# A change to a kernel

A Trainium2 kernel in raw Bass. Each change is traced through the code before it is run; then its result is given, and at the end why.

## The inputs

From the reference program:

~~~python
D_MODEL = 1024
BATCH = 1
SEQ = 256
DEPTH = 2
MIX_W = D_MODEL // 4
N_BRANCH = 4
CHUNK = 64
EPS = 1e-6
ROPE_BASE = 10000.0
CONV_K = 4
RET_HEADS = 4
RET_DK = MIX_W // RET_HEADS
RET_DV = MIX_W // RET_HEADS
SSD_HEADS = 4
SSD_P = MIX_W // SSD_HEADS
SSD_N = 128
SSD_GROUPS = 2
SSD_CONV_CH = MIX_W + 2 * SSD_GROUPS * SSD_N
GLA_HEADS = 4
GLA_DK = MIX_W // (2 * GLA_HEADS)
GLA_DV = MIX_W // GLA_HEADS
GLA_RANK = 16
GLA_TAU = 16.0
ML_HEADS = 4
ML_DK = MIX_W // ML_HEADS
ML_DV = MIX_W // ML_HEADS
D_FF = 2816
N_EXPERTS = 8
TOP_K = 2
EXPERT_FF = 2816
IN_SIZES = (
    MIX_W, MIX_W, MIX_W, MIX_W,
    MIX_W, SSD_CONV_CH, SSD_HEADS,
    GLA_HEADS * GLA_DK, GLA_HEADS * GLA_DK, MIX_W, MIX_W, GLA_RANK,
    2 * MIX_W, MIX_W, MIX_W, ML_HEADS, ML_HEADS,
    N_BRANCH * D_MODEL,
)
IN_COLS = sum(IN_SIZES)
MIX_WIDTH = D_MODEL
ATTN_WIDTH = MIX_WIDTH // 2
POOL_WIDTH = MIX_WIDTH - ATTN_WIDTH
HEAD_DIM = 64
N_HEADS = ATTN_WIDTH // HEAD_DIM
N_KV_HEADS = 2
def setup_inputs(seed=0):
    out = dict(first_inputs(seed))
    for name, value in second_inputs(seed + 1).items():
        if name != "x":
            out[name + "_2"] = value
    return out
def setup_inputs(seed=0):
    import zlib
    import numpy as np
    out = dict(_drawn_inputs(seed))
    spreads = {}
    factors = {'ret_norm_g': 7.205,
     'ssd_conv_b': 3.326,
     'ssd_norm_g': 4.197,
     'gla_b_alpha': 3.688,
     'gla_norm_g': 4.197,
     'ml_conv_b': 4.495,
     'ml_b_i': 64.0,
     'ml_norm_g': 8.0,
     'ffn_norm_g': 2.792,
     'b_in_2': 4.612,
     'g_pre_mix_2': 3.868,
     'g_post_mix_2': 4.072,
     'g_pre_ffn_2': 3.47,
     'g_post_ffn_2': 4.366}
    for name, (base, spread) in spreads.items():
        noise = np.random.default_rng([zlib.crc32(name.encode()), seed]).standard_normal(out[name].shape)
        drawn = base * np.exp(spread * noise) if base else spread * noise
        out[name] = jnp.asarray(drawn.astype(out[name].dtype))
    for name, factor in factors.items():
        out[name] = (out[name] * factor).astype(out[name].dtype)
    return out
~~~

## The kernel

This version passes the check below. Parts that the changes do not touch are left out, as marked.

~~~python
from contextlib import ExitStack
import numpy as np
import concourse.bass as bass
from concourse import mybir
F32 = mybir.dt.float32
I32 = mybir.dt.int32
U8 = mybir.dt.uint8
F32R = mybir.dt.float32r
ALU = mybir.AluOpType
ACT = mybir.ActivationFunctionType
AXX = mybir.AxisListType.X
P = 128
T = 256
NT = T // P
# ... lines 15 to 17 left out
MIX = D // 4
NB = 4
NH = 4
HD = MIX // NH
# ... lines 22 to 26 left out
BANK = 512
# ... lines 28 to 35 left out
QH, KVH = 8, 2
# ... lines 37 to 39 left out
COLS = {}
# ... lines 41 to 46 left out
PIECE = 2048
# ... lines 48 to 55 left out
class Board:
# ... lines 57 to 60 left out
    def sem(self, name):
# ... lines 62 to 68 left out
class Engine:
# ... lines 70 to 74 left out
    def wait_ge(self, *names):
        for name in names:
            if name is None or self.board.joined(name):
                continue
            key = self.board.found(name)
            if self.split_piece is not None and not self.splitting:
                self.reach = max(self.reach, self.board.need.get(key, 0))
                self.split()
            if self.idle and key not in self.board.at:
                continue
            self.past(*self.board.at[key])
# ... lines 86 to 95 left out
    def past(self, sem, value):
        if self.passed.get(sem, 0) < value:
            self.passed[sem] = value
            self.unit.wait_ge(self.board.sem(sem), value)
    def own(self):
        if self.last is not None:
            self.past(*self.last)
    def then_inc(self, instruction, *names, sem=None, by=1):
        part = "" if sem else self.board.part
        sem = sem or part + self.done
        self.counts[sem] = self.counts.get(sem, 0) + by
        instruction.then_inc(self.board.sem(sem), by)
        for name in names:
            value = sem, self.counts[sem]
            assert self.board.at.setdefault((part, name), value) == value, (part, name)
            self.board.need[part, name] = max(self.reach, self.board.need.get((part, name), 0))
        if by == 1:
            self.last = (sem, self.counts[sem])
        return instruction
    def bank(self, name):
        return self.board.bank_of[self.board.part, name]
# ... lines 117 to 121 left out
class Tensor(Engine):
# ... lines 123 to 126 left out
    def take(self, name, ring="all"):
        rings = {"all": range(7), "modulation": range(7, 8), "low": range(4), "high": range(4, 8), "pair": range(2), "middle": range(2, 6),
                 "top": range(6, 8), "spare": range(4, 7)}
        i = self.turn.get(ring, 0)
        self.turn[ring] = i + 1
        b = rings[ring][i % len(rings[ring])]
        if b in self.held:
            self.wait_ge(("free", self.held[b]))
        self.held[b] = name
        self.board.bank_of[self.board.part, name] = self.banks[b]
        return self.banks[b]
    def look_ahead(self):
        pieces, first = self.board.in_ring, (self.unread or [self.taken])[0]
        here, oldest = bisect_left(pieces, self.taken), bisect_left(pieces, first)
        behind = pieces[here:min(here + self.ahead, oldest + NSPLIT)]
        self.reach = max([self.reach] + [p + 1 for p in behind if p < first + NRAW])
    def then_inc(self, instruction, *names, **how):
        for name in names:
            if name[0] == "read" and name[1] in self.unread:
                self.unread.remove(name[1])
                self.look_ahead()
        return super().then_inc(instruction, *names, **how)
# ... lines 149 to 153 left out
def program(nc, a, out):
    with ExitStack() as ctx:
        def sb(stage, name, n, dt=F32):
            return stage.enter_context(nc.sbuf_tensor(name, [P, n], dt))[:, :]
        tok3 = lambda ap: ap.rearrange("p (t n) -> p t n", t=NT)
        heads = lambda ap: ap.rearrange("p (t h n) -> p t h n", t=NT, h=NH)
        tiles = lambda ap: ap.rearrange("p (c t) -> p c t", t=T)
        rep = lambda ap, n: ap.unsqueeze(1).broadcast_to([P, n, ap.shape[-1]])
# ... lines 162 to 177 left out
        bank8 = ctx.enter_context(nc.psum_tensor("bank", [P, 8 * BANK], F32))
# ... lines 179 to 187 left out
        def const(name):
            o, n = CONST[name]
            return cst[:, o:o + n]
        def col(name, l, i=0, n=1, rows=P):
            o = COLUMN[(name, l)] + i
            return cols[0:rows, o:o + n]
# ... lines 194 to 244 left out
        fg = sb(stage, "final_gain", D)
        inner = ExitStack()
        hf32 = sb(inner, "router_tokens", KD * T)
        idx = inner.enter_context(nc.sbuf_tensor("idx", [P, NT * NE], mybir.dt.uint32))
# ... lines 249 to 252 left out
        pick, put = sb(way, "pick", NT * NE * P, F32R), sb(way, "put", NE * T, F32R)
        pick4 = pick.rearrange("p (t e n) -> p t e n", t=NT, e=NE)
        put3 = put.rearrange("p (e t) -> p e t", e=NE)
        gathered = [tuple(sb(way, f"slots_{z}{i}", KD * 2 * P, F32R).rearrange("p (k n) -> p k n", k=KD)
                          for z in ("hi", "lo")) for i in range(2)]
        out_hi, out_lo = sb(way, "outputs_hi", D, F32R), sb(way, "outputs_lo", D, F32R)
        ff_mem["sparse"] = ff_memory(way, "moe_sparse", 1)
        way.close()
        inner.close()
        xhi, xlo = tok3(hThi), tok3(hTlo)
        router3 = tiles(hf32)
        mod = sb(stage, "mod", MOD)
        m3 = mod.rearrange("p (s d) -> p s d", s=6)
        attention = ExitStack()
        tables_in = sb(attention, "attention_tables", a["poolm"].shape[1])
        poolm, rot2 = tables_in[:, 0:4 * SC], tables_in[:, 4 * SC:4 * SC + P]
# ... lines 269 to 278 stand in the diff
        attended = [both_attended[:, half_of(i)] for i in range(2)]
        by_head = lambda ap: ap.rearrange("p (h n) -> p h n", h=QH)
# ... lines 281 to 287 stand in the diff
        inner.close()
        inner = ExitStack()
        beside = sb(inner, "hi_beside", PIECE, F32R), sb(inner, "lo_beside", PIECE, F32R)
        inner.close()
        attention.close()
        stage.close()
        def chunk_rows(w, k0, nk, c0, n):
            return w[k0 * P:(k0 + nk) * P, c0:c0 + n].rearrange("(k p) n -> p k n", p=P)
        def half_piece(w, k0, c0):
            return PIECE, [(lambda ap: ap.rearrange("p (k n) -> p k n", k=4), chunk_rows(w, k0, 4, c0, BANK))]
# ... lines 298 to 321 left out
        full = lambda parts, n=2 * P: [z[:, 0:KD * n].rearrange("p (k n) -> p k n", k=KD) for z in parts]
# ... lines 323 to 354 left out
        def tensor_program(t):
            mm, transpose = t.unit.matmul, t.unit.transpose
            def group(dst, pairs, start=True, stop=True):
                for i, (l_, r_) in enumerate(pairs):
                    m = mm(dst, l_, r_, start=start and i == 0, stop=stop and i == len(pairs) - 1)
                    if i < len(pairs) - 1:
                        continue
                return m
            def product(dst, quads, start=True, stop=True):
                return group(dst, [z for (lh, ll), (rh, rl) in quads for z in ((lh, rh), (lh, rl), (ll, rh))], start, stop)
# ... lines 365 to 381 left out
            def transposes(bank, blocks):
                for j, block in enumerate(blocks):
                    m = transpose(bank[:, j * P:(j + 1) * P], block, ident)
                return m
# ... lines 386 to 393 left out
            def stat_tokens(k, tt):
                return hi3[:, k, pick_tokens(tt)], lo3[:, k, pick_tokens(tt)]
            def project_tokens(name, w, c0, stage, halves=range(2), ring="all"):
                for half in halves:
                    read, parts = piece(name, half_piece(w, 4 * half, c0))
                    for tt in range(NT):
                        token_product(name, parts, stage, half, tt, ring, *([read] if tt == NT - 1 else []))
            def project_by_tokens(name, w, c0, stage, ahead=lambda tt, half: None):
                both = []
                for tt in range(NT):
                    for half in range(2):
# ... lines 405 to 407 left out
                        read, parts = both[half]
# ... lines 409 to 416 left out
            def project_features(w, c, stage, bank, at):
                for tt in range(NT):
                    t.wait_ge(("hT", stage, tt))
                return product(bank[:, at:at + T], [((w[0][:, k, c:c + P], w[1][:, k, c:c + P]), (hi3[:, k, :], lo3[:, k, :]))
                                                    for k in range(KD)])
            def two_features(name, w, c0, stage, lo_on="V"):
                read, parts = piece(name, full_piece(w, c0), lo_on)
# ... lines 424 to 426 left out
                t.then_inc(m, ("full", name), read)
            def modulation_piece(l, c, k):
                bank = t.take(("mod", l, c), "modulation") if k == 0 else t.bank(("mod", l, c))
                t.wait_ge("c_ready")
                read, w = piece(("d", l, c, k), wide_piece(a["ada_w"][l], k, c * PIECE), None)
# ... lines 432 to 434 left out
                t.then_inc(m, read, *([("full", ("mod", l, c))] if k == KD - 1 else []))
# ... lines 436 to 449 left out
            def normed_features(l, b, ring="all"):
                t.wait_ge(("normed", l, b))
                bank = t.take(("yT", l, b), ring)
                t.then_inc(transposes(bank, [tok3(obuf)[:, tt, c * P:(c + 1) * P] for c in range(2) for tt in range(NT)]),
# ... lines 454 to 471 left out
            def mixer_step(l, step):
                w, here = a["w_in"][l], (l, "mix")
                kind, _, n = step.partition(".")
                if step == "z":
                    read, parts = piece(("z", l), strips_piece(w, [(COLS[z], 32) for z in ("sdt", "ga", "mi", "mf")]))
                    bank = t.take(("z", l))
                    t.then_inc(project_features(full(parts, P), 0, here, bank, 0), ("full", ("z", l)), read)
                elif step == "alpha":
# ... lines 480 to 483 left out
                    t.then_inc(group(bank[:, 0:T], [(cols[0:16, at:at + P], gate_feat[0:16, :])]), ("full", ("alpha", l)))
# ... lines 485 to 497 left out
                elif step == "p1.3":
                    read, parts = piece(("p1z", l), full_piece(w, COLS["sz"]))
                    wf = full(parts)
                    for tt in range(NT):
                        bank = t.take(("p1z", l, tt))
                        m = product(bank[:, 0:MIX], [(stat_tokens(k, tt), (wf[0][:, k, :], wf[1][:, k, :])) for k in range(KD)])
                        t.then_inc(m, ("full", ("p1z", l, tt)), *([read] if tt else []))
# ... lines 505 to 522 left out
                elif kind[0] == "g" and kind[1] != "l":
# ... lines 524 to 528 left out
                    read, parts = held[name]
# ... lines 530 to 543 left out
            def merge(l, b, tokens):
# ... lines 545 to 547 left out
                read, parts = held[name]
                w, yp = pairs_of(parts), [tiles(z) for z in y_parts[b % 2]]
                t.wait_ge(("y", l, b))
                for tt in tokens:
                    for hf in range(2):
# ... lines 553 to 557 left out
                        t.then_inc(m, ("full", ("a", l, b, tt, hf)), *([read, ("y_read", l, b)] if tt and hf else []))
            def retention(l, n):
                if n == 1:
                    for i in range(2):
# ... lines 562 to 564 left out
                        t.then_inc(group(bank[:, :], [(const("rot"), rot_raw[:, 2 * i * T:2 * (i + 1) * T])]),
# ... lines 566 to 619 left out
            def feed_forward(tag, key, nt, nets, tokens, ready, ring_up, ring_y, between, first_features=None, last_features=None):
# ... lines 621 to 657 left out
                for i in range(len(todo) + 2):
# ... lines 659 to 666 left out
                    elif i < len(todo):
                        for half in range(2):
                            read, parts = up_weights(i, half)
# ... lines 670 to 673 left out
                    if i >= 2:
# ... lines 675 to 678 left out
                        if nt == 1 or i < len(todo):
                            read, parts = down_weights(i - 2)
# ... lines 681 to 698 left out
            def experts_router(l):
# ... lines 700 to 713 left out
                t.then_inc(group(bank[0:1, 2 * NE:3 * NE], [(const("ones")[:, 0:1], taken8[:, 0:NE]),
# ... lines 715 to 722 left out
            def sparse_experts(l):
# ... lines 724 to 736 left out
                def scatter(e, tt):
                    t.wait_ge(("put_ready", e // 2))
                    for hf in range(2):
                        t.wait_ge(("outputs", e, hf))
                        bank = t.take(("back", e, tt, hf), "middle" if e == NE - 1 else "top")
                        m = group(bank[:, :], [(put3[:, e, pick_tokens(tt)], z[:, half_of(hf)]) for z in (out_hi, out_lo)])
# ... lines 743 to 753 left out
                    gather(0, k)
                t.ahead = AHEAD
                feed_forward("sparse", ("moe",), 1, nets_of(l), tokens, lambda e, tt, k: ("slots_ready", e // 2, k), "middle", "pair", between)
                for step in behind_chunks:
                    run(step)
            def second_mixer(l, here):
                w = a["w_in2"][l]
                def rotate(i):
# ... lines 762 to 773 stand in the diff
                        bank = t.take(("q2", l, i, j))
# ... lines 775 to 797 stand in the diff
                rotate(0)
                next(second)
                def head_scores(tt, h4):
                    nk = (tt + 1) * P
                    t.wait_ge(("qrot", l, h4), ("qrot", l, 2))
                    for odd in range(2):
                        bank = t.take(("att", l, tt, h4, odd))
                        rows = slice(odd * HD, (odd + 1) * HD)
                        for j in range(2):
                            m = mm(bank[:, j * T:j * T + nk], qrot3[rows, 2 * h4 + j, pick_tokens(tt)],
                                   qrot3[rows, 4 + (h4 ^ odd), 0:nk], start=True, stop=True)
                        t.then_inc(m, ("full", ("att", l, tt, h4, odd)))
                def pooled_sums(pair):
                    bank = t.take(("pool", l, pair))
                    t.wait_ge(("u", l))
                    for g_ in (2 * pair, 2 * pair + 1):
                        gs, at = slice(g_ * P, (g_ + 1) * P), (g_ % 2) * T
                        group(bank[:, at:at + P], [(ut3[:, 0, gs], pm3[:, g_, 0:P])])
                        m = group(bank[:, at + P:at + T], [(ut3[:, 0, gs], pm3[:, g_, P:T]), (ut3[:, 1, gs], pm3[:, g_, T:SC])])
                    t.then_inc(m, ("full", ("pool", l, pair)))
                def pooled_mix(pair):
                    bank = t.take(("poolw", l, pair))
                    t.wait_ge(("pooled", l, pair))
                    for g_ in (2 * pair, 2 * pair + 1):
# ... lines 822 to 877 left out
                read, parts = out_piece(0, 1)
# ... lines 879 to 886 left out
                for tt in range(NT):
                    for i, (hf, half) in enumerate(rest):
                        if tt == 0:
                            three.append(out_piece(hf, half))
                        read, parts = three[i]
# ... lines 892 to 942 left out
        def split_high(s, p):
# ... lines 944 to 952 left out
            s.then_inc(s.unit.activation(split_slots(p)[0][:, 0:n], slot_of_ring(raw, p, NRAW)[:, 0:n], ACT.Copy),
                       ("hi", p), sem="weights_hi")
        def split_low(e, p, sem):
# ... lines 956 to 958 left out
            e.then_inc(e.unit.tensor_tensor(lo[:, 0:n], slot_of_ring(raw, p, NRAW)[:, 0:n], hi[:, 0:n].bitcast(F32), ALU.subtract),
                       ("lo", p), sem=sem)
# ... lines 961 to 966 left out
        def two_ways(e, sparse, dense):
            start = e.state()
            def way(part, steps):
# ... lines 970 to 978 left out
                e.unit.sem_inc(board.sem(e.done + "_way_end"), 1)
# ... lines 980 to 1003 left out
        def scalar_program(s):
            act, load = s.unit.activation, s.unit.dma_start
# ... lines 1006 to 1022 left out
            def modulation_row(l, c):
# ... lines 1024 to 1028 left out
                s.then_inc(load(mod_raw[l:l + 1, c * PIECE:(c + 1) * PIECE], mod_row), ("row_out", l, c), sem="modulation_row_out", by=16)
                row_of_chunk[0] = "row_out", l, c
            def collect_modulation(l):
# ... lines 1032 to 1034 left out
                for i, src in enumerate((mod_raw[l], a["ada_b"][l], a["mod_gain"][l])):
                    s.then_inc(load(v3[:, i, :], rows48(src)), *([("mod_rows", l)] if i == 2 else []), sem="modulation_rows_in", by=16)
            def store_modulation(l):
                s.wait_ge(("mod_made", l))
                s.then_inc(load(mod_ready[l].rearrange("(r n) -> r n", n=P), mrow[0:MOD // P, 0:P]), ("mod_out", l),
                           sem="modulation_out", by=16)
            def load_shift_and_scale(l, half):
                c0 = 3 * half * D
                s.then_inc(load(mod[:, c0:c0 + 2 * D], mod_ready[l:l + 1, c0:c0 + 2 * D].broadcast_to([P, 2 * D])), ("mod_in", l, half),
                           sem=f"shift_in_{half}", by=16)
            def load_gate(l, half):
                c0 = (3 * half + 2) * D
                s.then_inc(load(mod[:, c0:c0 + D], mod_ready[l:l + 1, c0:c0 + D].broadcast_to([P, D])), ("gate_in", l, half),
                           sem=f"gate_in_{half}", by=16)
# ... lines 1049 to 1055 stand in the diff
                s.then_inc(load(rows_t, a["rows1"][l:l + 1, :].broadcast_to([P, 4 * MIX + NH])), ("row_parameters", l),
                           sem="row_parameters_in", by=16)
            def side(name, bank, dst, c0, tt):
                s.then_inc(act(tok3(dst)[:, tt], bank[:, c0:c0 + MIX], ACT.Tanh, scale=0.5), ("side_tanh", name, tt))
            def conv_in(l, name, bank_name, pad3, conv3, i):
                s.wait_ge(("full", bank_name), (name + "_padded", l))
                s.then_inc(act(pad3[:, 2 * i:2 * i + 2, PAD:], tiles(s.bank(bank_name)[:, :]), ACT.Copy), ("free", bank_name))
                s.own()
                for c in (2 * i, 2 * i + 1):
                    s.then_inc(act(conv3[:, c, :], pad3[:, c, 0:T], ACT.Identity, scale=col(name + "_w", l, c),
                                   bias=col(name + "_b", l, c)), (name + "_first", l, c))
# ... lines 1067 to 1080 left out
            def head_outputs(l, name):
                for tt in range(NT):
                    s.wait_ge(("full", ((name, l), tt)))
                    s.then_inc(act(tok3(obuf)[:, tt], s.bank(((name, l), tt))[:, 0:MIX], ACT.Copy), ("free", ((name, l), tt)),
# ... lines 1085 to 1088 left out
            def mixer_step(l, step):
# ... lines 1090 to 1097 left out
                elif step == "rows1":
                    s.then_inc(act(aneg[0:NH, :], col("a_log", l, rows=NH), ACT.Exp), ("aneg", l))
# ... lines 1100 to 1103 left out
                elif step in ("p0.0", "p0.1"):
                    i = int(n)
                    s.wait_ge(("full", ("p0", l, i)))
                    s.then_inc(act(tiles(rot_raw)[:, 2 * i:2 * i + 2, :], tiles(s.bank(("p0", l, i))[:, :]), ACT.Copy),
                               ("rot_raw", l, i), ("free", ("p0", l, i)))
                elif step == "p0.2":
                    for tt in range(NT):
                        s.wait_ge(("full", (("p0v", l), tt)))
                        bank = s.bank((("p0v", l), tt))
                        s.then_inc(act(tok3(rv)[:, tt], bank[:, 0:MIX], ACT.Copy), *([("rv", l)] if tt else []))
# ... lines 1114 to 1123 left out
                elif step == "p2.2":
                    for tt in range(NT):
                        s.wait_ge(("full", (("p2v", l), tt)))
                        bank = s.bank((("p2v", l), tt))
                        s.then_inc(act(mva4[:, tt, :, 0:HD], bank[:, 0:MIX].rearrange("p (h n) -> p h n", h=NH), ACT.Copy),
                                   *([("mva", l)] if tt else []))
                        s.then_inc(act(tok3(mo)[:, tt], bank[:, MIX:2 * MIX], ACT.Tanh, scale=0.5), ("free", (("p2v", l), tt)),
# ... lines 1131 to 1136 left out
                elif step == "p3.1":
                    for tt in range(NT):
                        s.wait_ge(("full", (("p3v", l), tt)))
                        bank = s.bank((("p3v", l), tt))
                        s.then_inc(act(tok3(gv)[:, tt], bank[:, 0:MIX], ACT.Copy), *([("gv", l)] if tt else []))
# ... lines 1142 to 1146 left out
                elif kind[0] == "g" and kind[1] != "l" and n[1] == "b":
                    b, hf = int(kind[1]), int(n[0])
                    s.wait_ge(("merged", l, b - 2) if b >= 2 else None)
                    for tt in range(NT):
                        name = ("g", l, b, hf), tt
                        s.wait_ge(("full", name))
                        s.then_inc(act(tok3(gate_t[b % 2])[:, tt, half_of(hf)], s.bank(name)[:, :], ACT.Tanh, scale=0.5),
# ... lines 1154 to 1202 left out
            def sparse_experts(l):
# ... lines 1204 to 1209 left out
                def run(step):
                    if step is not None and step[0] == "put":
                        pair = step[1]
                        s.wait_ge(("full", ("put", pair)))
                        s.then_inc(act(put3[:, 2 * pair:2 * pair + 2, :], tiles(s.bank(("put", pair))[:, :]), ACT.Copy),
# ... lines 1215 to 1262 left out
            def second_mixer(l):
# ... lines 1264 to 1272 left out
                for g_ in range(4):
                    s.wait_ge(("full", ("poolw", l, g_ // 2)))
                    s.then_inc(act(hi3[:, 4 + g_, :], s.bank(("poolw", l, g_ // 2))[:, (g_ % 2) * T:(g_ % 2 + 1) * T], ACT.Copy,
# ... lines 1276 to 1287 left out
            s.then_inc(load(cols[:, at:at + KD], a["cols"][:, at:at + KD]), "c_in", sem="c_in", by=16)
            s.then_inc(load(cst[:, 0:FIRST], a["const"][:, 0:FIRST]), "first_tables", sem="first_tables_in", by=16)
            s.then_inc(load(cols[:, 0:at], a["cols"][:, 0:at]), "columns", sem="columns_in", by=16)
            s.wait_ge("c_in")
            s.then_inc(act(cc, col("c", 0, 0, KD), ACT.Silu), "c_ready")
            for l in range(DEPTH):
# ... lines 1294 to 1314 left out
                if l % 2 == 0:
                    collect_modulation(l)
                    def between(i):
                        if i == 0:
                            s.then_inc(load(angles[:, 3 * T:4 * T].bitcast(I32), a["positions"].broadcast_to([P, T])), "positions",
                                       sem="positions_in", by=16)
# ... lines 1321 to 1370 left out
        def vector_program(v):
            tensor, scalar, stt = v.unit.tensor_tensor, v.unit.tensor_scalar, v.unit.scalar_tensor_tensor
            vcopy, scan, reduce = v.unit.tensor_copy, v.unit.tensor_tensor_scan, v.unit.tensor_reduce
# ... lines 1374 to 1429 left out
            def head_norm(l, b, side_, lone=False):
# ... lines 1431 to 1439 left out
                g_ = src.rearrange("p (g n) -> p g n", n=w_)
# ... lines 1441 to 1445 left out
            def merge(l, b, tokens):
                g3 = tok3(gate_t[b % 2])
                v.wait_ge(("gate", l, b))
                for tt in tokens:
                    for hf in range(2):
# ... lines 1451 to 1453 left out
                        here, sum_ = g3[:, tt, half_of(hf)], merged3[:, tt, half_of(hf)]
# ... lines 1455 to 1471 left out
            def mixer_step(l, step):
# ... lines 1473 to 1628 left out
                elif step == "glaE":
# ... lines 1630 to 1634 left out
                    for i in range(8):
                        half = ((P,) + GLA_LEVELS)[i]
                        two = lambda ap: ap.rearrange("p (n c) -> p n c", c=2 * half)
                        v.then_inc(tensor(two(glaX[i]), two(glaG), two(glaG)[:, :, half - 1:half].broadcast_to([P, T // (2 * half), 2 * half]),
# ... lines 1639 to 1648 left out
            def gla(l, n):
                if n == 10:
                    v.then_inc(tensor(tok3(gr), tok3(gr), grow(2), ALU.mult))
# ... lines 1652 to 1662 left out
                    v.then_inc(tensor(xo, xo, v.bank(names(tt, hf))[:, :], ALU.add), ("free", names(tt, hf)),
                               *([("x_added", l, where, tt)] if hf else []))
# ... lines 1665 to 1695 left out
            def pick_slots(pair):
                for tt in range(NT):
                    e = tt * NE + 2 * pair
                    v.then_inc(tensor(pick4[:, tt, 2 * pair:2 * pair + 2, :], rep(const("slots"), 2),
                                      slot_of[:, e:e + 2].unsqueeze(2).broadcast_to([P, 2, P]), ALU.is_equal), *([("picked", pair)] if tt else []))
            def experts_router(l):
                v.wait_ge(("full", "logits"))
                v.then_inc(vcopy(lg, v.bank("logits")[:, 0:NT * NE]), ("free", "logits"))
# ... lines 1704 to 1712 left out
                v.then_inc(vcopy(idf, idx[:, :]))
# ... lines 1714 to 1716 left out
                for tt in range(NT):
                    v.then_inc(scalar(first8[:, e8(tt)], const("iota8"), idf[:, tt * NE:tt * NE + 1], None, ALU.is_equal))
                    v.then_inc(scalar(lg[:, e8(tt)], const("iota8"), idf[:, tt * NE + 1:tt * NE + 2], None, ALU.is_equal))
# ... lines 1720 to 1726 left out
                v.then_inc(tensor(slot_of, taken8, places[:, 0:NT * NE], ALU.mult), ("free", "places"))
                v.own()
                v.then_inc(vcopy(flag[0:1, :], most[0:1, :]), "slots_known")
# ... lines 1730 to 1745 left out
            def sparse_experts(l):
                def run(step):
# ... lines 1748 to 1754 left out
                    elif step[0] == "gather":
# ... lines 1756 to 1758 left out
                        for j in range(2):
                            v.then_inc(stt(lo[:, k + j, :], v.bank(("slots", pair, k))[:, j * T:(j + 1) * T], col("ffn_g", l, k + j),
# ... lines 1761 to 1808 left out
                def add(tt):
                    v.wait_ge(("root", where, tt))
                    v.own()
                    v.then_inc(stt(x3[:, tt], xn3[:, tt], stat[:, 4 + tt:5 + tt], x3[:, tt], ALU.mult, ALU.add), ("x_added", where, tt))
# ... lines 1813 to 1864 left out
            def second_mixer(l):
                def rotate(i):
                    two = slice(2 * i, 2 * i + 2)
                    v.wait_ge(("full", ("rot2", l, i)))
                    v.then_inc(tensor(qrot3[:, two, :], tiles(v.bank(("rot2", l, i))[:, :]), rep(sn_, 2), ALU.mult), ("free", ("rot2", l, i)))
                    v.then_inc(tensor(qraw3[:, two, :], qraw3[:, two, :], rep(cs_, 2), ALU.mult))
                    v.own()
                    v.then_inc(tensor(qrot3[:, two, :], qrot3[:, two, :], qraw3[:, two, :], ALU.add), ("qrot", l, i))
                def queries(i, j):
                    v.wait_ge(("full", ("q2", l, i, j)))
                    v.then_inc(scalar(qraw3[:, 2 * i + j, :], v.bank(("q2", l, i, j))[:, 0:T], col("b_q", l, 2 * i + j), None, ALU.add),
                               ("free", ("q2", l, i, j)), *([("qraw", l, i)] if j else []))
                eight = lambda z, tt: z[:, tt * QH:(tt + 1) * QH]
                def masked(tt, h4):
                    nk = (tt + 1) * P
                    for odd in range(2):
# ... lines 1881 to 1883 left out
                        v.then_inc(stt(prob[tt][:, 4 * h4 + odd:4 * h4 + odd + 3:2, 0:nk], b3, HD ** -0.5,
                                       rep(banded[:, 0:nk] if tt else causal, 2), ALU.mult, ALU.add), ("free", name))
                def greatest(tt):
                    v.own()
                    v.then_inc(reduce(eight(max8, tt), prob[tt][:, :, 0:(tt + 1) * P], AXX, ALU.max))
                    v.own()
                    v.then_inc(tensor(eight(max8, tt), eight(max8, tt), sink8, ALU.max))
                    v.own()
                    v.then_inc(scalar(eight(neg8, tt), eight(max8, tt), -1.0, None, ALU.mult), ("neg_max", l, tt))
                    v.then_inc(tensor(eight(max8, tt), sink8, eight(max8, tt), ALU.subtract), ("sink_low", l, tt))
# ... lines 1894 to 1909 stand in the diff
                queries(1, 0)
                rotate(2)
                rotate(0)
                queries(1, 1)
                v.wait_ge(("attention_tables", 0))
                v.own()
                masked(0, 0)
                masked(1, 0)
# ... lines 1918 to 1924 left out
                for pair in range(2):
                    v.wait_ge(("full", ("pool", l, pair)))
                    v.then_inc(vcopy(pooled[:, 2 * pair * T:2 * (pair + 1) * T], v.bank(("pool", l, pair))[:, :]), ("pooled", l, pair),
                               ("free", ("pool", l, pair)))
                for h2 in range(QH // 2):
# ... lines 1930 to 1932 left out
                    v.then_inc(vcopy(probT_[0][:, 2 * h2:2 * h2 + 2, 0:P], b3), ("free", name),
# ... lines 1934 to 1940 left out
                for g_ in range(4):
                    v.wait_ge(("poolw_hi", l, g_ // 2))
                    v.then_inc(stt(lo3[:, 4 + g_, :], v.bank(("poolw", l, g_ // 2))[:, (g_ % 2) * T:(g_ % 2 + 1) * T], col("pool_scale", l, g_),
# ... lines 1944 to 1956 left out
            def rope_step(i):
# ... lines 1958 to 1964 left out
                if i == 1:
                    v.wait_ge("positions")
                    v.then_inc(vcopy(ang, angles[:, 3 * T:4 * T].bitcast(I32)))
                    v.own()
                    v.then_inc(scalar(ang, ang, const("invf"), None, ALU.mult))
# ... lines 1970 to 1988 left out
                elif i == 7:
                    v.wait_ge(("rope", 2), ("rope", 5))
                    v.then_inc(scalar(sn_, sn_, const("rotrow"), None, ALU.mult))
                    v.then_inc(scalar(cs_, cs_, const("rotrow"), const("restrow"), ALU.mult, ALU.add))
# ... lines 1993 to 2033 left out
        def gpsimd_program(g):
            tensor, scalar = g.unit.tensor_tensor, g.unit.tensor_scalar
            def inverse_root(dst, sums, n, ready, name):
# ... lines 2037 to 2039 left out
                g.then_inc(tensor(dst, dst, const("power").broadcast_to(list(dst.shape)), ALU.pow), name)
# ... lines 2041 to 2043 left out
            def collect_modulation(l):
# ... lines 2045 to 2048 left out
                g.then_inc(tensor(v3[:, 0, :], v3[:, 0, :], const("scale_rows")[0:MOD // P, :].broadcast_to([MOD // P, P]), ALU.add))
# ... lines 2050 to 2061 left out
            def joined():
                for tt in range(NT):
# ... lines 2064 to 2070 left out
                    g.then_inc(tensor(both, both, const("power"), ALU.pow), ("root", "modulated", 0, 0, tt))
# ... lines 2072 to 2093 left out
        def sync_program(d):
            for tt in range(NT):
                d.then_inc(d.unit.dma_start(x3[:, tt], a["x"][0, pick_tokens(tt), :]), ("x_in", tt), sem=f"x{tt}_in", by=16)
            for p, (_, _, _, loads) in enumerate(plan):
                before = p - NRAW
                d.wait_ge(None if before < 0 else ("read", before) if plan[before][1] is None else ("lo", before))
                for view, src in loads:
                    d.then_inc(d.unit.dma_start(view(slot_of_ring(raw, p, NRAW)), src), sem=landed(p)[0], by=16)
                if p == 2:
                    d.then_inc(d.unit.dma_start(cst[:, FIRST:], a["const"][:, FIRST:]), sem="tables_in", by=16)
                    d.then_inc(d.unit.dma_start(lmask, a["lmask"]), "tables", sem="tables_in", by=16)
            for tt in range(NT):
                d.wait_ge(("x_added", ("ffn2", DEPTH - 1), tt))
                d.then_inc(d.unit.dma_start(out[0, pick_tokens(tt), :], x3[:, tt, :]), *(["stored"] if tt else []), sem="result_out", by=16)
# ... lines 2108 to 2140 left out
def constant_tables():
    parts, at = [], 0
    p = np.arange(P)
    def add(name, table):
        nonlocal at
        table = np.broadcast_to(np.asarray(table, np.float32), (P, np.shape(table)[-1]))
        CONST[name] = (at, table.shape[1])
        at += table.shape[1]
        parts.append(table)
    add("ident", np.eye(P))
    add("power", np.full((P, 1), -0.5))
    half = HD // 2
    rot = np.zeros((P, P))
    for m in range(P):
        if m % HD < half:
# ... lines 2156 to 2163 left out
    i = np.concatenate([np.arange(T), np.arange(P, T)])
    j = np.concatenate([np.zeros(T), np.full(P, P)])[None, :] + p[:, None]
    lag = i[None, :] - j
    tri = lag >= 0
    log_gamma = np.log1p(-np.exp2(-5.0 - np.arange(NH)))
    add("decay", np.concatenate([np.where(tri, np.exp(np.maximum(lag, 0) * g), 0) * HD ** -0.5 for g in log_gamma], 1))
    add("tri", tri)
    add("ones", np.ones((P, T)))
# ... lines 2172 to 2180 stand in the diff
        r = m % HD
        if r < hr:
            rot2[m + hr, m] = -1.0
        elif r < ROT:
            rot2[m - hr, m] = 1.0
    inv2 = (np.float32(500000.0) ** (-np.arange(0, ROT, 2, dtype=np.float32) / np.float32(ROT))).astype(np.float32)
    add("invf", np.where(p % HD < ROT, inv2[(p % HD) % hr], 0.0)[:, None])
    add("rotrow", (p % HD < ROT).astype(np.float32)[:, None])
    add("restrow", (p % HD >= ROT).astype(np.float32)[:, None])
# ... lines 2190 to 2202 left out
def column_parameters(v):
    parts, at = [], 0
    def add(name, l, table):
        nonlocal at
        if table.shape[0] < P:
            table = np.concatenate([table, np.zeros((P - table.shape[0], table.shape[1]), table.dtype)], 0)
        COLUMN[(name, l)] = at
        at += table.shape[1]
        parts.append(table)
    chunks = lambda r: r.reshape(-1, P).T
    for l in range(DEPTH):
        add("mix_g", l, chunks(v["mix_norm_g"][l]))
        add("ffn_g", l, chunks(v["ffn_norm_g"][l]))
        add("ssd_conv_w", l, chunks(v["ssd_conv_w"][l].reshape(-1)))
        add("ssd_conv_b", l, chunks(v["ssd_conv_b"][l]))
        add("ml_conv_w", l, chunks(v["ml_conv_w"][l].reshape(-1)))
        add("ml_conv_b", l, chunks(v["ml_conv_b"][l]))
        add("b_alpha", l, chunks(v["gla_b_alpha"][l]))
        add("w_alpha", l, v["gla_w_alpha"][l])
# ... lines 2222 to 2229 stand in the diff
    return np.concatenate(parts, 1)
def arrange(v):
    const, lmask, poolm = constant_tables()
    rows1 = np.concatenate([v["ret_norm_g"], v["ssd_norm_g"], v["gla_norm_g"], v["ml_norm_g"], v["ssd_d"]], 1)
    same = np.ones((DEPTH, D), np.float32)
    mod_gain = np.concatenate([same, v["g_pre_mix_2"], v["g_post_mix_2"], same, v["g_pre_ffn_2"], v["g_post_ffn_2"]], 1)
    arrays = {
        "const": const, "lmask": lmask, "poolm": poolm, "cols": column_parameters(v), "rows1": rows1,
        "mod_gain": mod_gain, "final_g": v["final_norm_g"][None, :], "x": v["x"], "positions": v["positions_2"], "ada_w": v["ada_w_2"],
        "ada_b": v["ada_b_2"], "w_in2": v["w_in_2"], "b_in2": v["b_in_2"], "sinks": v["sinks_2"],
# ... lines 2240 to 2257 left out
~~~

## The check

Each version is built for the chip and then run in the instruction-level simulator with its race detector on. The run must end, and the outputs must be finite and agree with the reference within bounds. A version can fail by a data race, a semaphore race, a deadlock, NaN or inf, wrong values, a read of memory that it has not written, or a refusal by the build. The simulator fills memory that was never written with NaN and refuses most reads of bytes that still belong to an earlier tile. The race detector takes semaphore waits and drains, with what follows from them, as order. Queue order serves between TensorE's matmuls and transposes, except in the row-tile case below; on another engine it does not order a compute instruction's write after an earlier compute instruction's read, whatever the distance. It also counts as data races, when nothing orders them, two engines on one PSUM bank and 32-partition quadrant, reads included; two matmuls from different row tiles of one tiling mode into one bank and quadrant; and two Pool instructions in which different Q7 cores both read or both write the same 16 partitions, the cores being counted from each operand's start partition. A wait on an engine's compute instruction covers its earlier compute instructions. Most reads of SBUF or PSUM bytes last written under another tensor's name are refused, padding included.

## Change 1, to the kernel above

~~~diff
--- before.py
+++ after.py
@@ -269,10 +269,10 @@
         causal, banded = tables_in[:, 4 * SC + P:4 * SC + 2 * P], tables_in[:, 4 * SC + 2 * P:]
         pm3 = poolm.rearrange("p (g n) -> p g n", g=4)
         pw = sb(attention, "pool_weights", 4 * P).rearrange("p (g n) -> p g n", g=4)
-        brow = sb(attention, "bias_rows", P + BANK)
+        brow = sb(attention, "bias_rows", 2 * P + BANK)
         inner = ExitStack()
         qraw, qrot = sb(inner, "qraw", 6 * T), sb(inner, "qrot", 6 * T)
-        vtok, utok = sb(inner, "vtok", NT * P), sb(inner, "utok", NT * BANK)
+        kvtok, utok = sb(inner, "keys_values", NT * 2 * P), sb(inner, "utok", NT * BANK)
         probT = sb(inner, "probT", QH * T)
         pooled = sb(inner, "pooled", 4 * T)
         both_attended = sb(inner, "attended", 2 * BANK)
@@ -281,7 +281,8 @@
         prob = [by_head(fg), by_head(xn)]
         probT_ = [by_head(qraw[:, 0:QH * P]), by_head(probT)]
         squared, scaled = (pooled, both_attended), tok3(probT)
-        qraw3, qrot3, vt3, ut3 = tiles(qraw), tiles(qrot), tok3(vtok), tok3(utok)
+        qraw3, qrot3, kv3, ut3 = tiles(qraw), tiles(qrot), tok3(kvtok), tok3(utok)
+        vt3, swapped3 = kv3[:, :, P:2 * P], tok3(utok[:, 0:NT * P])
         inner.close()
         inner = ExitStack()
         ff_mem["ffn2"] = ff_memory(inner, "ffn2", NT)
@@ -762,12 +763,17 @@
                     bank = t.take(("rot2", l, i))
                     t.wait_ge(("qraw", l, i), ("attention_tables", 0))
                     t.then_inc(group(bank[:, :], [(rot2, qraw[:, 2 * i * T:2 * (i + 1) * T])]), ("full", ("rot2", l, i)))
-                def values(tt):
+                def keys_values(tt):
                     for half in range(2):
                         t.wait_ge(("hT", here, tt, 4 * half))
-                        m = product(v_bank[:, tt * P:(tt + 1) * P], [(stat_tokens(k, tt), (wf[0][:, k, P:2 * P], wf[1][:, k, P:2 * P]))
-                                                                     for k in range(4 * half, 4 * half + 4)], half == 0, half == 1)
+                        m = product(kv_banks[tt][:, 0:2 * P],
+                                    [(stat_tokens(k, tt), (wf[0][:, k, :], wf[1][:, k, :])) for k in range(4 * half, 4 * half + 4)],
+                                    half == 0, half == 1)
                     return m
+                def turn_keys():
+                    bank = t.take(("kT", l))
+                    t.wait_ge(("keys_by_tokens", l))
+                    t.then_inc(transposes(bank, [z[:, tt, 0:P] for z in (kv3, swapped3) for tt in range(NT)]), ("full", ("kT", l)))
                 def queries(i):
                     read, parts = piece(("q2", l, i), full_piece(w, i * 2 * P))
                     for j in range(2):
@@ -775,23 +781,19 @@
                         m = project_features(full(parts), j * P, here, bank, 0)
                         t.then_inc(m, ("full", ("q2", l, i, j)), *([read] if j else []))
                         yield
-                v_bank = t.take(("v2", l))
+                kv_banks = [t.take(("kv2", l, tt)) for tt in range(NT)]
                 features(xn3, here, lambda tt, k: ("modulated", l, 0, tt), (0,))
                 t.ahead = 0
                 read, parts = piece(("kv2", l), full_piece(w, 512))
                 wf = full(parts)
-                values(0)
+                t.then_inc(keys_values(0), ("full", ("kv2", l, 0)))
                 features(xn3, here, lambda tt, k: ("modulated", l, 0, tt), (1,))
                 t.ahead = AHEAD
                 t.look_ahead()
-                t.then_inc(values(1), ("full", ("v2", l)))
-                bank = t.take(("k2", l))
-                t.then_inc(project_features(wf, 0, here, bank, 0), ("full", ("k2", l)), read)
+                t.then_inc(keys_values(1), ("full", ("kv2", l, 1)), read)
                 first, second = queries(0), queries(1)
                 next(first)
-                bank = t.take(("swap", l))
-                t.wait_ge(("kraw", l))
-                t.then_inc(group(bank[:, 0:T], [(const("swap"), qraw3[:, 4, :])]), ("full", ("swap", l)))
+                turn_keys()
                 next(first)
                 next(second)
                 rotate(2)
@@ -1049,7 +1051,7 @@
             def load_attention(l):
                 if l == 0:
                     s.then_inc(load(tables_in, a["poolm"]), ("attention_tables", 0), sem="attention_tables_in", by=16)
-                s.then_inc(load(brow, a["b_in2"][l:l + 1, 640:1280].broadcast_to([P, P + BANK])), sem="attention_rows_in", by=16)
+                s.then_inc(load(brow, a["b_in2"][l:l + 1, 512:1280].broadcast_to([P, 2 * P + BANK])), sem="attention_rows_in", by=16)
                 s.then_inc(load(sink8, a["sinks"][l:l + 1, :].broadcast_to([P, QH])), sem="attention_rows_in", by=16)
                 s.then_inc(load(pw, a["pool_w"][l].rearrange("g p n -> p g n")), ("attention_rows", l), sem="attention_rows_in", by=16)
             def load_row_parameters(l):
@@ -1894,16 +1896,20 @@
                 def tokens_of_pool(tt):
                     name = ("u2", l), tt
                     v.wait_ge(("full", name))
-                    v.then_inc(tensor(ut3[:, tt, :], v.bank(name)[:, :], brow[:, P:P + BANK], ALU.add), ("free", name),
+                    v.then_inc(tensor(ut3[:, tt, :], v.bank(name)[:, :], brow[:, 2 * P:], ALU.add), ("free", name),
                                *([("u", l)] if tt else []))
-                v.wait_ge(("attention_rows", l), ("full", ("v2", l)))
-                v.then_inc(tensor(vt3, v.bank(("v2", l))[:, 0:T].rearrange("p (t n) -> p t n", t=NT), rep(brow[:, 0:P], NT), ALU.add),
-                           ("v", l), ("free", ("v2", l)))
-                v.wait_ge(("full", ("k2", l)))
-                v.then_inc(scalar(qraw3[:, 4, :], v.bank(("k2", l))[:, 0:T], col("b_k", l), None, ALU.add), ("kraw", l), ("free", ("k2", l)))
+                v.wait_ge(("attention_rows", l))
+                for tt in range(NT):
+                    v.wait_ge(("full", ("kv2", l, tt)))
+                    v.then_inc(tensor(kv3[:, tt, :], v.bank(("kv2", l, tt))[:, 0:2 * P], brow[:, 0:2 * P], ALU.add),
+                               ("free", ("kv2", l, tt)), *([("v", l)] if tt else []))
+                    v.own()
+                    for g_ in range(KVH):
+                        v.then_inc(vcopy(swapped3[:, tt, g_ * HD:(g_ + 1) * HD], kv3[:, tt, (1 - g_) * HD:(2 - g_) * HD]),
+                                   *([("keys_by_tokens", l)] if tt and g_ else []))
                 queries(0, 0)
-                v.wait_ge(("full", ("swap", l)))
-                v.then_inc(vcopy(qraw3[:, 5, :], v.bank(("swap", l))[:, 0:T]), ("qraw", l, 2), ("free", ("swap", l)))
+                v.wait_ge(("full", ("kT", l)))
+                v.then_inc(vcopy(qraw3[:, 4:6, :], tiles(v.bank(("kT", l))[:, :])), ("qraw", l, 2), ("free", ("kT", l)))
                 queries(0, 1)
                 if l == 0:
                     normed(1)
@@ -2172,9 +2178,6 @@
     add("iota8", np.arange(NE)[None, :])
     add("scale_rows", np.isin(p // (D // P), (1, 4)).astype(np.float32)[:, None])
     add("slots", np.arange(1, P + 1)[None, :])
-    swap = np.zeros((P, P))
-    swap[(p + HD) % P, p] = 1.0
-    add("swap", swap)
     hr = ROT // 2
     rot2 = np.zeros((P, P))
     for m in range(P):
@@ -2222,8 +2225,6 @@
         for name, key in (("dt_bias", "ssd_dt_bias"), ("a_log", "ssd_a_log"), ("b_i", "ml_b_i"), ("b_f", "ml_b_f")):
             add(name, l, v[key][l].reshape(NH, 1))
         add("b_q", l, chunks(v["b_in_2"][l, 0:512]))
-        k = chunks(v["b_in_2"][l, 512:640])
-        add("b_k", l, k)
         add("pool_scale", l, chunks(v["pool_scale_2"][l]))
     add("router", 0, v["router_w"][0].reshape(KD, P, NE).transpose(1, 0, 2).reshape(P, KD * NE))
     add("c", 0, chunks(v["c_2"][0]))
~~~

### Trace

1. The diff, hunk by hunk.
- Hunk 1: `brow` grows to `2 * P + BANK` = 768 columns; `vtok` (256 columns) becomes `kvtok`, tensor "keys_values", 512 columns.
- Hunk 2: `vt3 = kv3[:, :, P:2 * P]`; `swapped3` aliases `utok[:, 0:256]` as [128, 2, 128].
- Hunk 3, TensorE: `keys_values(tt)` projects keys and values by tokens into `kv_banks[tt][:, 0:256]`; `turn_keys` transposes four blocks into bank `("kT", l)` after `("keys_by_tokens", l)`.
- Hunk 4, TensorE: two banks are taken in place of one; the `k2` and `swap` banks go; `read` moves to `keys_values(1)`.
- Hunk 5, ScalarE queue: the `brow` load covers `b_in2` columns 512:1280.
- Hunk 6, VectorE: bias add into `kv3`, two copies per tile into `swapped3`, one copy of `kT` into `qraw3[:, 4:6, :]`; the pool bias moves to `brow[:, 2 * P:]`.
- Hunks 7 and 8, host: the `swap` table and the `b_k` column go.

2. Shapes and bias columns. The load source is 1280 − 512 = 768 wide, equal to `brow`. `brow[:, 0:256]` is `b_in2` 512:768: keys 512:640, values 640:768. `brow[:, 256:]` is 768:1280, 512 wide, the same columns as the old `brow[:, P:P + BANK]` (640 + 128 = 768). `wf = full(parts)` is [128, KD, 256] from column 512, so `wf[0][:, k, :]` holds keys then values, matching the bias order. The matmul output is 256 fp32 columns, inside one 512-column bank.

3. Accumulation. `keys_values(tt)` runs half 0 (k = 0..3) with start true, and half 1 (k = 4..7) with stop true. `group` sets `start` only on i = 0. Each tile has its own bank, so the first matmul for tt = 1 clears no bits of tt = 0. The Trainium skill, "PSUM — Partial Sum Buffer", states that such a matmul clears only the bank holding its output.

4. Values of the turned keys. `kv3[:, tt, 0:128]` is tokens × key features, bias added. For g_ = 0 the copy takes `kv3[:, tt, 64:128]` into `swapped3[:, tt, 0:64]`; for g_ = 1 it takes `0:64` into `64:128`. Feature m of the swapped block is key feature (m + 64) % 128. The old `swap[(p + HD) % P, p] = 1.0` as stationary operand gave output row p = input row (p + 64) % 128, which is the same map. The block list runs z outer, tt inner: kv tile 0, kv tile 1, swapped tile 0, swapped tile 1 at columns 0, 128, 256, 384. `tiles(bank)` is [128, 2, 256], so `qraw3[:, 4]` gets keys for 256 tokens and `qraw3[:, 5]` the swapped keys. All 512 columns are written before the copy reads them. The operands are fp32 SBUF blocks with `ident`, as `transposes` takes them.

5. Does the ring of banks deadlock? "all" has 7 banks. Printed takes, old order: v2, the `features` takes, k2, q2(0,0), swap, q2(0,1), q2(1,0), rot2(2), rot2(0), q2(1,1). New order: kv0, kv1, the `features` takes, q2(0,0), kT, q2(0,1), q2(1,0), rot2(2), rot2(0), q2(1,1). The count is unchanged; one take moves earlier. A `take` waits only on `("free", held)`. `features` is left out, so its number of takes is not known. A cycle would need a `features` take to come round to kv0 or kv1 while that bank's free depends on later TensorE work. `("free", kv0)` needs `("full", kv0)`, signalled right after `keys_values(0)`, and VectorE reaching the add. `("free", kv1)` needs `keys_values(1)`, after `features` (1,). A wrap onto kv1 needs 7 takes after it, so seven takes inside the two `features` calls. The old `v_bank` had this same dependence (full only after `values(1)`) at one position earlier, so it bounded those takes at six or fewer. With six, the last would land on kv0, whose free waits for VectorE. Whether VectorE work that `features` (1,) needs stands before the add is in omitted lines; in either arrangement `("full", kv0)` is already issued before `features` (1,), and a hang would need exactly six takes. `normed_features` shows four blocks per bank, which gives 8 blocks = 2 banks per tile, four in all.

6. Do the early takes block? `kv_banks` waits for the frees of at most two earlier holders before `features` (0,). Those holders belong to the previous stage, and `features` would take the second of those banks next anyway. No new dependence arises.

7. TensorE and VectorE handshake. VectorE order: add(0), copies, add(1), copies, `queries(0, 0)`, wait `kT`. TensorE order: `keys_values(1)`, q2(0,0), take `kT`, wait `keys_by_tokens`, transposes. `keys_by_tokens` needs only `("full", kv1)` and `("attention_rows", l)`, both independent of `turn_keys`. It sits on the last copy (tt = 1, g_ = 1), and a wait on it covers both adds and all four copies. `v.own()` orders each add before the copies that read `kv3`. The two copies write disjoint columns.

8. The alias: is the write of `ut3` ordered after TensorE reads `swapped3`? `tokens_of_pool(0)` writes `utok[:, 0:512]`, which overlaps `utok[:, 0:256]`. Its call is not among the printed VectorE lines up to `masked(1, 0)`, so it comes after `v.wait_ge(("full", ("kT", l)))`, which is signalled on the last transpose. The Trainium skill, "TensorE: Matmul & The Clock Gate", states that matmuls end in program order. Through the same chain the write follows the VectorE copies. Both views carry the name "utok".

9. Layer 1: are the new writes ordered after layer 0's reads? `swapped3` overwrites bytes that `pooled_sums` read on TensorE, and `kv3` overwrites keys read by the transposes and values read by the attention product. The writes follow `("full", ("kv2", 1, 0))`, a later TensorE instruction, which covers the earlier ones. VectorE's own layer 0 reads of `kv3` precede `keys_by_tokens`, which TensorE waited on, so they are ordered too. `qraw3[:, 4:6]` is written after the `kT` wait, later than the old write of chunk 4.

10. Removed waits. `("full", v2)`, `("full", k2)`, `("kraw", l)` and `("full", swap)` go. `project_features` for k2 carried the `("hT", stage, tt)` waits; `queries` repeats them through its own `project_features`. The kv piece is last read by `keys_values(1)`, which now carries `read`. `("v", l)` is on add(1) and covers add(0). `("qraw", l, 2)` now sits on the one copy that writes both chunks.

11. Layout. `brow` grows 512 bytes and `kvtok` 1024 bytes per partition; `cst` shrinks by up to 512 bytes. The total cannot be formed. Tensors after `brow`, `ffn2` memory and `beside` included, shift over earlier stages' bytes by 512 bytes, and those after `kvtok` by 1536 bytes. The `brow` load now reaches 512 bytes further; the call site of `load_attention` and its waits are left out. Within a layer each new read of "keys_values" and "utok" follows a write under that name, by steps 7 and 8.

12. Forecast. No printed line yields a certain fault. The riskiest new access is the `ut3` write over `swapped3`, closed by `v.wait_ge(("full", ("kT", l)))`. The remaining risk lies in the shifted overlap of `brow` and in SBUF space, neither decidable from the printed lines. The version should pass.

Verdict before the run: it passes the check (chance of passing: 77 in 100).

### Result

The version passed the check. It also gave the right result on a Trainium2 chip.

## Why change 1 passed

A near version failed with a data race:

~~~text
PsumBankConflict: PSUM bank conflict (core 0): DVE READ(bank) and the earlier PE WRITE(bank) both use PSUM bank 2, partitions 0-31, and nothing orders them: the earlier instruction is PE instruction #7463 and engine DVE is only synchronized with PE instructions through #7439.
Prior Instruction I-15632 :  PE Matmult out=[dt.float32@bank_set+1280:[[4096, 128], [1, 256]]] in=[dt.float32r@whi_set+5888:[[6144, 128], [1, 256]], dt.float32r@hTlo_set+1920:[[2048, 128], [1, 128]]] start_tensor_calc=False stop_tensor_calc=True tile_size=(128, 128) tile_position=(0, 0)  update:S[tensor_done]++1
[cut]
~~~

From that version to this one:

~~~diff
--- before.py
+++ after.py
@@ -767,5 +767,5 @@
                     for half in range(2):
                         t.wait_ge(("hT", here, tt, 4 * half))
-                        m = product(kv_bank[:, tt * 2 * P:(tt + 1) * 2 * P],
+                        m = product(kv_banks[tt][:, 0:2 * P],
                                     [(stat_tokens(k, tt), (wf[0][:, k, :], wf[1][:, k, :])) for k in range(4 * half, 4 * half + 4)],
                                     half == 0, half == 1)
@@ -782,5 +782,5 @@
                         t.then_inc(m, ("full", ("q2", l, i, j)), *([read] if j else []))
                         yield
-                kv_bank = t.take(("kv2", l))
+                kv_banks = [t.take(("kv2", l, tt)) for tt in range(NT)]
                 features(xn3, here, lambda tt, k: ("modulated", l, 0, tt), (0,))
                 t.ahead = 0
@@ -1900,9 +1900,8 @@
                                *([("u", l)] if tt else []))
                 v.wait_ge(("attention_rows", l))
-                bank = v.bank(("kv2", l))
                 for tt in range(NT):
                     v.wait_ge(("full", ("kv2", l, tt)))
-                    v.then_inc(tensor(kv3[:, tt, :], bank[:, tt * 2 * P:(tt + 1) * 2 * P], brow[:, 0:2 * P], ALU.add),
-                               *([("v", l), ("free", ("kv2", l))] if tt else []))
+                    v.then_inc(tensor(kv3[:, tt, :], v.bank(("kv2", l, tt))[:, 0:2 * P], brow[:, 0:2 * P], ALU.add),
+                               ("free", ("kv2", l, tt)), *([("v", l)] if tt else []))
                     v.own()
                     for g_ in range(KVH):
@@ -2180,7 +2179,4 @@
     add("scale_rows", np.isin(p // (D // P), (1, 4)).astype(np.float32)[:, None])
     add("slots", np.arange(1, P + 1)[None, :])
-    swap = np.zeros((P, P))
-    swap[(p + HD) % P, p] = 1.0
-    add("swap", swap)
     hr = ROT // 2
     rot2 = np.zeros((P, P))
@@ -2230,6 +2226,4 @@
             add(name, l, v[key][l].reshape(NH, 1))
         add("b_q", l, chunks(v["b_in_2"][l, 0:512]))
-        k = chunks(v["b_in_2"][l, 512:640])
-        add("b_k", l, k)
         add("pool_scale", l, chunks(v["pool_scale_2"][l]))
     add("router", 0, v["router_w"][0].reshape(KD, P, NE).transpose(1, 0, 2).reshape(P, KD * NE))
~~~

The easiest place to break was the PSUM layout of the two token tiles. VectorE now reads tile 0 after `("full", ("kv2", l, 0))`, with no wait on `keys_values(1)`, which TensorE may still be running. The line that keeps this right is `kv_banks = [t.take(("kv2", l, tt)) for tt in range(NT)]`, with each product written to `kv_banks[tt][:, 0:2 * P]`, so the read and the later matmuls fall in different banks.

The near version packed both tiles into one bank, `kv_bank[:, tt * 2 * P:(tt + 1) * 2 * P]`. The message names a matmul at `bank_set+1280`, 256 wide: 1280 = 2 × 512 + 256, columns 256:512 of bank 2, which is tile 1's range. The VectorE read is cut from the message; the printed lines leave only the add for tt = 0 on columns 0:256. VectorE was synchronized only through #7439, while the add for tt = 1 waits on `("full", ("kv2", l, 1))`, which is signalled by #7463, the closing matmul of tile 1.

The rule comes from the message and from the Trainium skill, "PSUM — Partial Sum Buffer": two engines on one bank and quadrant collide even at disjoint columns. The original kernel also held both tiles in `v_bank`, but read it once, after `("full", ("v2", l))` on `values(1)`.

The trace in hindsight. Steps 7 and 8 closed the handshake and the `utok` alias through the `kT` wait, which carried the forecast. The real risk was missed. Step 3 noted that each tile has its own bank, but only for the accumulation bits; no step set the VectorE add on tile 0 against `keys_values(1)` as a bank collision. Step 12 ranked the alias as riskiest instead.

Steps 5 and 6 rested on the left-out `features`, whose four takes were inferred from `normed_features`; step 8 placed the left-out call of `tokens_of_pool`; step 11 left space and the `brow` overlap open. The pass settles the ring, the space and the overlap for this version.

To carry over. When a change splits one "full" signal into a signal per tile, so that a reader starts while TensorE still writes the next tile, check that the two tiles sit in different PSUM banks or quadrants; disjoint columns of one bank do not separate them.
